# A change to a kernel

A Trainium2 kernel in Tile. Each change is traced through the code before it is run; then its result is given, and at the end why.

## The reference

~~~python
import math
import jax, jax.numpy as jnp
from jax import lax
import numpy as np
D_MODEL = 2048
BATCH = 1
SEQ = 1024
DEPTH = 1
D_MIX = D_MODEL
SB_HEADS = 8
SB_HEAD_DIM = 128
SB_WIDTH = SB_HEADS * SB_HEAD_DIM
DF_HEADS = 8
DF_QK_DIM = 64
DF_V_DIM = 2 * DF_QK_DIM
DF_WIDTH = DF_HEADS * DF_V_DIM
ROPE_DIM = DF_QK_DIM // 4
ROPE_THETA = 500000.0
PLE_DIM = 256
Q_BLOCK = 128
NORM_EPS = 1e-6
SUBLN_EPS = 1e-5
LAMBDA_STD = 0.1
IN_SIZES = (SB_WIDTH, SB_WIDTH, SB_WIDTH, SB_WIDTH,
            DF_HEADS * 2 * DF_QK_DIM, DF_HEADS * 2 * DF_QK_DIM,
            DF_WIDTH, DF_WIDTH)
IN_COLS = sum(IN_SIZES)
kernel_name = "hybrid_stickbreak_diffattn_ple"
def rmsnorm(x, g, eps=NORM_EPS):
    xf = x.astype(jnp.float32)
    y = xf * lax.rsqrt(jnp.mean(xf * xf, axis=-1, keepdims=True) + eps)
    return (y * g.astype(jnp.float32)).astype(x.dtype)
def partial_rope(x, pos):
    half = ROPE_DIM // 2
    inv_freq = ROPE_THETA ** (-jnp.arange(0, ROPE_DIM, 2, dtype=jnp.float32) / ROPE_DIM)
    ang = pos.astype(jnp.float32)[:, None] * inv_freq[None, :]
    cos = jnp.cos(ang)[:, None, None, :].astype(x.dtype)
    sin = jnp.sin(ang)[:, None, None, :].astype(x.dtype)
    x1 = x[..., :half]
    x2 = x[..., half:ROPE_DIM]
    rot = jnp.concatenate([x1 * cos - x2 * sin, x2 * cos + x1 * sin], axis=-1)
    return jnp.concatenate([rot, x[..., ROPE_DIM:]], axis=-1)
def stick_breaking_attention(q, k, v):
    B, S, H, Dh = q.shape
    nb = S // Q_BLOCK
    scale = Dh ** -0.5
    kpos = jnp.arange(S)
    qb = q.reshape(B, nb, Q_BLOCK, H, Dh).transpose(1, 0, 2, 3, 4)
    def block(args):
        qi, bi = args
        z = jnp.einsum('bqhd,bkhd->bhqk', qi, k).astype(jnp.float32) * scale
        qpos = bi * Q_BLOCK + jnp.arange(Q_BLOCK)
        mask = kpos[None, :] < qpos[:, None]
        log_not_beta = jnp.where(mask, -jax.nn.softplus(z), 0.0)
        later = lax.cumsum(log_not_beta, axis=3, reverse=True) - log_not_beta
        w = jnp.where(mask, jnp.exp(jax.nn.log_sigmoid(z) + later), 0.0)
        return jnp.einsum('bhqk,bkhd->bqhd', w.astype(v.dtype), v)
    out = lax.map(block, (qb, jnp.arange(nb)))
    return out.transpose(1, 0, 2, 3, 4).reshape(B, S, H, Dh)
def differential_attention(q, k, v, lam):
    B, S, H, _, dq = q.shape
    nb = S // Q_BLOCK
    scale = dq ** -0.5
    kpos = jnp.arange(S)
    qb = q.reshape(B, nb, Q_BLOCK, H, 2, dq).transpose(1, 0, 2, 3, 4, 5)
    def block(args):
        qi, bi = args
        s = jnp.einsum('bqhcd,bkhcd->bhcqk', qi, k).astype(jnp.float32) * scale
        qpos = bi * Q_BLOCK + jnp.arange(Q_BLOCK)
        mask = kpos[None, :] <= qpos[:, None]
        pr = jax.nn.softmax(jnp.where(mask, s, -jnp.inf), axis=-1)
        a = pr[:, :, 0] - lam * pr[:, :, 1]
        return jnp.einsum('bhqk,bkhd->bqhd', a.astype(v.dtype), v)
    out = lax.map(block, (qb, jnp.arange(nb)))
    return out.transpose(1, 0, 2, 3, 4).reshape(B, S, H, v.shape[-1])
def setup_inputs(seed: int = 0) -> dict:
    key = jax.random.key(seed)
    ks = jax.random.split(key, 16)
    f32 = jnp.float32
    nrm = lambda k, shape, scale: jax.random.normal(k, shape, f32) * scale
    return {
        "x": nrm(ks[0], (BATCH, SEQ, D_MODEL), 1.0),
        "p": nrm(ks[1], (DEPTH, BATCH, SEQ, PLE_DIM), 1.0),
        "norm_mix_g": 1.0 + nrm(ks[2], (DEPTH, D_MODEL), 0.02),
        "w_in": nrm(ks[3], (DEPTH, D_MODEL, IN_COLS), D_MODEL ** -0.5),
        "lambda_q1": nrm(ks[4], (DEPTH, DF_QK_DIM), LAMBDA_STD),
        "lambda_k1": nrm(ks[5], (DEPTH, DF_QK_DIM), LAMBDA_STD),
        "lambda_q2": nrm(ks[6], (DEPTH, DF_QK_DIM), LAMBDA_STD),
        "lambda_k2": nrm(ks[7], (DEPTH, DF_QK_DIM), LAMBDA_STD),
        "subln_g": 1.0 + nrm(ks[8], (DEPTH, DF_V_DIM), 0.02),
        "w_out": nrm(ks[9], (DEPTH, D_MIX, D_MODEL), D_MIX ** -0.5),
        "norm_ple_g": 1.0 + nrm(ks[10], (DEPTH, D_MODEL), 0.02),
        "w_ple_gate": nrm(ks[11], (DEPTH, D_MODEL, D_MODEL), D_MODEL ** -0.5),
        "w_ple_proj": nrm(ks[12], (DEPTH, PLE_DIM, D_MODEL), PLE_DIM ** -0.5),
        "norm_final_g": 1.0 + nrm(ks[13], (D_MODEL,), 0.02),
    }
def reference(x, p, norm_mix_g, w_in, lambda_q1, lambda_k1, lambda_q2, lambda_k2, subln_g,
              w_out, norm_ple_g, w_ple_gate, w_ple_proj, norm_final_g):
    B, S, _ = x.shape
    pos = jnp.arange(S)
    split_at = [int(v) for v in np.cumsum(IN_SIZES)[:-1]]
    h = x
    for i in range(DEPTH):
        lambda_init = 0.8 - 0.6 * math.exp(-0.3 * i)
        hn = rmsnorm(h, norm_mix_g[i])
        proj = hn @ w_in[i]
        sb_q, sb_k, sb_v, sb_g, df_q, df_k, df_v, df_g = jnp.split(proj, split_at, axis=-1)
        sb_shape = (B, S, SB_HEADS, SB_HEAD_DIM)
        sb_out = stick_breaking_attention(sb_q.reshape(sb_shape), sb_k.reshape(sb_shape),
                                          sb_v.reshape(sb_shape)).reshape(B, S, SB_WIDTH)
        qk_shape = (B, S, DF_HEADS, 2, DF_QK_DIM)
        dq = partial_rope(df_q.reshape(qk_shape), pos)
        dk = partial_rope(df_k.reshape(qk_shape), pos)
        lam = (jnp.exp(jnp.sum(lambda_q1[i] * lambda_k1[i]).astype(jnp.float32))
               - jnp.exp(jnp.sum(lambda_q2[i] * lambda_k2[i]).astype(jnp.float32))
               + lambda_init)
        df_out = differential_attention(dq, dk, df_v.reshape(B, S, DF_HEADS, DF_V_DIM), lam)
        df_out = rmsnorm(df_out, subln_g[i], SUBLN_EPS) * (1.0 - lambda_init)
        df_out = df_out.reshape(B, S, DF_WIDTH)
        mixed = jnp.concatenate([sb_out * jax.nn.silu(sb_g), df_out * jax.nn.silu(df_g)], axis=-1)
        h = h + mixed @ w_out[i]
        gate = jax.nn.sigmoid(rmsnorm(h, norm_ple_g[i]) @ w_ple_gate[i])
        h = h + gate * (p[i] @ w_ple_proj[i])
    return rmsnorm(h, norm_final_g)
_drawn_inputs = setup_inputs
def setup_inputs(seed=0):
    import zlib
    import numpy as np
    out = dict(_drawn_inputs(seed))
    spreads = {}
    factors = {'norm_mix_g': 3.93,
     'lambda_k1': 6.312,
     'lambda_q2': 6.707,
     'subln_g': 69.371,
     'norm_ple_g': 200.0,
     'norm_final_g': 21.283,
     'p': 3.172,
     'w_ple_gate': 4.517,
     'w_ple_proj': 3.175}
    for name, (base, spread) in spreads.items():
        noise = np.random.default_rng([zlib.crc32(name.encode()), seed]).standard_normal(out[name].shape)
        drawn = base * np.exp(spread * noise) if base else spread * noise
        out[name] = __import__('jax').numpy.asarray(drawn.astype(out[name].dtype))
    for name, factor in factors.items():
        out[name] = (out[name] * factor).astype(out[name].dtype)
    return out
~~~

## The kernel

This version passes the check below. Parts that the changes do not touch are left out, as marked.

~~~python
import math
from collections import deque
from contextlib import ExitStack
from functools import partial
import numpy as np
import concourse.bass as bass
import concourse.tile as tile
from concourse import mybir
from concourse import bacc as _bacc
from concourse.bass_utils import run_bass_kernel_spmd
F32 = mybir.dt.float32
F32R = mybir.dt.float32r
BF16 = mybir.dt.bfloat16
AF = mybir.ActivationFunctionType
ALU = mybir.AluOpType
AX = mybir.AxisListType
P = 128
D = 2048
S = 1024
HALF = 512
NK = D // P
H = 8
SB_SCALE = 128.0 ** -0.5
# ... lines 24 to 29 stand in the diff
TURN = 76
LAG = 15
# ... lines 32 to 37 stand in the diff
ROPE = (1.5, 5, 7, 8.5, 12, 14, 15.5), (1.5, 13, 14.5, 16, 19.5, 21.5, 23)
LAM0 = 0.8 - 0.6 * math.exp(0.0)
NEG = -1.0e30
def build(nc, tc, ap):
    with ExitStack() as ctx:
        _body(ctx, nc, tc, ap)
def _body(ctx, nc, tc, ap):
    PSUM = bass.MemoryType.PSUM
    const = ctx.enter_context(tc.tile_pool(name="const", bufs=1))
    xp = ctx.enter_context(tc.tile_pool(name="xp", bufs=1))
    wp = ctx.enter_context(tc.tile_pool(name="wp", bufs=2))
    ev = ctx.enter_context(tc.tile_pool(name="ev", bufs=1))
    pp = ctx.enter_context(tc.tile_pool(name="pp", bufs=2, space=PSUM))
    dram = ctx.enter_context(tc.tile_pool(name="dram", bufs=1, space=bass.MemoryType.DRAM))
    V, G, A, T = nc.vector, nc.gpsimd, nc.scalar, nc.tensor
# ... lines 53 to 57 left out
    lamv = ev.tile([P, 4, 64], F32, name="lamv", tag="sm", bufs=5)
# ... lines 59 to 71 left out
    def consts_late():
# ... lines 73 to 76 left out
        V.tensor_tensor(lam, lsum[:, 0:1], lsum[:, 1:2], op=ALU.subtract)
        V.tensor_scalar(lam, lam, LAM0, None, op0=ALU.add)
    lastadd, lastx, lastw, lastsig = [None], [None], [None], [None]
    def rstd_from(ms, scale, eps_t, eps, out, t):
        A.activation(out, ms, AF.Ln, bias=eps_t[:, 0:1], scale=scale)
        A.activation(out, out, AF.Exp, scale=-0.5)
        V.scalar_tensor_tensor(t, ms, eps / scale, out, op0=ALU.add, op1=ALU.mult)
        V.scalar_tensor_tensor(t, t, -0.5 * scale, out, op0=ALU.mult, op1=ALU.mult)
        V.scalar_tensor_tensor(out, t, 1.5, out, op0=ALU.add, op1=ALU.mult)
    class SumSq:
        def __init__(self, pool, tag, bufs=1, sq=("sq", 2)):
            self.sq = sq
            self.acc = pool.tile([P, HALF], F32, name="ssq", tag=tag, bufs=bufs)
            self.first = True
            self.tail = []
        def add(self, t, eng=G):
            if self.first:
                A.activation(self.acc, t, AF.Square)
                self.first = False
            else:
                s = ev.tile([P, HALF], F32, name="sq", tag=self.sq[0], bufs=self.sq[1])
                A.activation(s, t, AF.Square)
                lastadd[0] = eng.tensor_tensor(self.acc, self.acc, s, op=ALU.add)
        def add_last(self, ts):
            for t in ts:
                s = ev.tile([P, HALF], F32, name="sq", tag="sq", bufs=2)
                A.activation(s, t, AF.Square)
                self.tail.append(s)
        def rstd(self, pool, tag):
            ps = pp.tile([P, HALF], F32, name="ssps", tag="t")
            n = len(self.tail)
            T.matmul(ps, ones, self.acc, start=True, stop=n == 0)
            for i, s in enumerate(self.tail):
                T.matmul(ps, ones, s, start=False, stop=i == n - 1)
            out = pool.tile([P, HALF], F32, name="rstd", tag=tag, bufs=1)
            rstd_from(ps, 1.0 / NK, eps6, EPS, out, self.acc)
            return out
    def split_scaled(kt, src, gcol, place=None):
        place = kt if place is None else place
        h = xp.tile([P, HALF], F32R, name=f"xh{kt}", tag=f"xh{place}")
        l = xp.tile([P, HALF], F32R, name=f"xl{kt}", tag=f"xl{place}")
        if gcol is None:
            lastx[0] = A.copy(h, src)
            V.tensor_tensor(l, src, h.bitcast(F32), op=ALU.subtract)
        else:
            lastx[0] = A.activation(h, src, AF.Copy, scale=gcol)
            V.scalar_tensor_tensor(l, src, gcol, h.bitcast(F32), op0=ALU.mult, op1=ALU.subtract)
        return h, l
    def wprep(wsrc, pc, half, hd, by_halves=False, later=False):
        raw = wp.tile([P, 2, 2, 2, P], F32, name="wraw", tag="wraw", bufs=2)
        hi = wp.tile([P, 2, 2, 2, P], F32R, name="whi", tag="whi")
        lo = wp.tile([P, 2, 2, 2, P], F32R, name="wlo", tag="wlo")
        keep = wlo_d[hd, pc]
        def low(o):
            V.tensor_tensor(lo[:, o], raw[:, o], hi[:, o].bitcast(F32), op=ALU.subtract)
# ... lines 132 to 138 stand in the diff
        def part(o):
            lastw[0] = nc.sync.dma_start(raw[:, o], wsrc[pc][:, o])
            if later:
                return
            split(o)
        part(slice(0, 1 if by_halves else 2))
        if later:
            return hi, lo, partial(split, slice(0, 2))
        return hi, lo, partial(part, slice(1, 2))
    class Stream:
        def __init__(self):
            units = [(ap["w_in"][hd], half, hd) for half in (1, 0) for hd in ORDER]
            self.todo = deque((w, pc, half, hd) for w, half, hd in units for pc in range(4))
            self.ready = deque()
        def prep(self, **kw):
            hi, lo, second = wprep(*self.todo.popleft(), **kw)
            self.ready.append((hi, lo))
            return second
        def take(self):
            if not self.ready:
                self.prep()
            r = self.ready.popleft()
# ... lines 161 to 163 left out
    class Side:
        def __init__(self):
# ... lines 166 to 168 left out
            self.wlo = 3
        def add(self, steps):
            self.q = sorted(self.q + [(self.now + t, fn) for t, fn in steps], key=lambda e: e[0])
        def tick(self):
            self.now += 1
            while self.q and self.q[0][0] < self.now:
                self.q.pop(0)[1]()
        def later(self, dt, fn):
            if self.written:
                self.add([(dt - 1, fn)])
# ... lines 179 to 184 stand in the diff
        if acc is None:
            acc = [pp.tile([P, HALF], F32, name=f"acc{c}", tag="acc", bufs=2) for c in range(2)]
        for pc in range(4):
            if mid and pc in mid:
                mid[pc]()
            hi, lo = stream.take()
            for c in range(2):
                for j in range(4):
                    k2, kh = j // 2, j % 2
                    xh, xl = X[pc * 2 + k2 + 8 * kh]
                    first = pc == 0 and j == 0
                    last = pc == 3 and j == 3
                    T.matmul(acc[c], hi[:, k2, kh, c, :], xh, start=first, stop=False)
                    T.matmul(acc[c], hi[:, k2, kh, c, :], xl, start=False, stop=False)
                    T.matmul(acc[c], lo[:, k2, kh, c, :], xh, start=False, stop=last)
                    side.tick()
        return acc
    mixed_d = dram.tile([2, NK, P, HALF], F32, name="mixed_d", tag="mixed_d")
    comb_d = dram.tile([2, 4, 4, P, HALF], F32, name="comb_d", tag="comb_d")
    xcomb_d = dram.tile([4, 4, P, HALF], F32, name="xcomb_d", tag="xcomb_d")
    vgpart_d = dram.tile([NVG, P, HALF], F32, name="vgpart_d", tag="vgpart_d")
    vg_d = dram.tile([2, 2, NVG, P, HALF], F32, name="vg_d", tag="vg_d")
    h_d = dram.tile([2, NK, P, HALF], F32, name="h_d", tag="h_d")
    part_d = dram.tile([8, P, HALF], F32, name="part_d", tag="part_d")
    half_d = dram.tile([2, NK, P, HALF], F32, name="half_d", tag="half_d")
    k_d = dram.tile([2 * H, P, 2 * HALF], F32R, name="k_d", tag="k_d")
    kl_d = dram.tile([H, P, HALF], F32R, name="kl_d", tag="kl_d")
    v_d = dram.tile([2 * H, P, 2 * HALF], F32R, name="v_d", tag="v_d")
    KA = [[(H + 4 * ph + i, 4 * ph + i) for i in range(4)] for ph in range(2)]
    def mixed(half, hd, t):
        ph, second, i = hd % H // 4, hd < H, hd % 4
        S1, S2, S3, S4 = [comb_d[ph, j, i] for j in range(4)]
        if half == 1 or second:
            nc.sync.dma_start(mixed_d[half, hd], t)
        if half == 1:
            n = ev.tile([P, HALF], F32, name="neg", tag="xt", bufs=4)
# ... lines 221 to 234 left out
    def attention(at, pz, half, hd, q, qz, K, KL, VV, sg, vg, rcol):
        sb = hd < H
# ... lines 237 to 247 left out
        def scores(c, rb):
            z = pz.tile([P, S], F32, name="z", tag="z")
            rs = slice(rb * P, rb * P + P)
            for ki, k in enumerate(K):
# ... lines 252 to 329 left out
        def values():
# ... lines 331 to 338 left out
            def low():
                V.tensor_tensor(v[:, 1], vps, v[:, 0].bitcast(F32), op=ALU.subtract)
                if half == 1:
                    G.dma_start(v_d[hd], v.rearrange("p a b c -> p (a b c)"))
# ... lines 343 to 356 left out
        def parts(pr, g, tp, wh, wl):
# ... lines 358 to 365 left out
            def high():
# ... lines 367 to 369 left out
            def low():
                if g == 0:
                    V.tensor_tensor(lead[:, 1], tp[:, 0, 0:P], lead[:, 0].bitcast(F32), op=ALU.subtract)
                V.tensor_tensor(wl[:, o, :], tp[:, o, :], wh[:, o, :].bitcast(F32), op=ALU.subtract)
            side.later(1, high)
            side.later(2, low)
        def mix(pr, g):
# ... lines 377 to 420 left out
            def low():
                both, sq, sqh = sqs[0]
                sql = ev.tile([P, HALF], F32R, name="sql", tag="xt", bufs=4)
                V.tensor_tensor(sql, sq, sqh.bitcast(F32), op=ALU.subtract)
                sqs[0] = both, sq, sqh, sql
            side.later(3, squared)
            side.later(5, low)
        def norm():
# ... lines 429 to 435 left out
            def step():
# ... lines 437 to 440 left out
                mixed(half, hd, sg)
            side.later(1, roots)
            side.later(4, step)
        n0 = nb // 2
        n1 = n0 - 1
        gap = GAP[half]
        if sb:
            b = TURN + LAG - 64
            ss, t0, t1, tv = [[b - 2 + 8 * rb] for rb in range(4)], b + 15, b + (36 if half else 32), 23
        else:
            t0 = TURN - 32
            ss = [[t0 - 20 + 8 * rb + 4 * c for c in range(2)] for rb in range(4)]
            t1, tv = t0 + 17, t0 - 4
        steps = [(t, partial(weights, rb, c)) for rb, ts in enumerate(ss) for c, t in enumerate(ts)]
        steps.append((tv, values))
        for pr, t, n in ((0, t0, n0), (1, t1, n1)):
            for g in range(n):
                if g:
                    steps.append((t + gap * g, partial(mix, pr, g - 1)))
                steps.append((t + gap * g, partial(turn, pr, g)))
            steps.append((t + gap * n, partial(mix, pr, n - 1)))
        if not sb:
            steps.append((t0 - 21.5, partial(A.preload_act_table_set, LOGS)))
            steps.append((t0 + 12, partial(A.preload_act_table_set, SIGS)))
            if half == 0 and hd == ORDER[-2]:
                steps.append((t0 + 42.4, partial(A.preload_act_table_set, LOGS)))
            steps.append((t0 + 44.5, norm))
        return steps
    with tc.tile_pool(name="at", bufs=2) as at, tc.tile_pool(name="pz", bufs=2, space=PSUM) as pz:
# ... lines 470 to 473 left out
        PLACE = {
            "A11": [("x", kt) for kt in KT[0:4]],
            "A12": [("x", kt) for kt in KT[4:8]],
# ... lines 477 to 482 left out
        WRING = [("wp", "whi"), ("at", "bt"), ("wp", "wlo"), ("at", "bt"), ("wp", "whi"), ("at", "bt"), ("wp", "wlo"),
                 ("at", "st"), ("at", "cs"), ("at", "st")]
        def ftile():
            return ev.tile([P, HALF], F32, name="hc", tag="f", bufs=4)
        class Seven:
            def __init__(self, w, n):
                self.w = w
                self.units = [(ph, u) for ph in range(2) for u in range(n)]
                self.wq, self.XC, self.T = {}, {}, {}
                self.made, self.late, self.slot = [], 0, 0
# ... lines 493 to 499 stand in the diff
                    hi = xp.tile([P, HALF], F32R, name=f"c{nm}h", tag=f"xh{t}")
                    lo = xp.tile([P, HALF], F32R, name=f"c{nm}l", tag=f"xl{t}")
                    return hi, lo
                hl = at.tile([P, 2, HALF], F32R, name=f"c{nm}", tag=t, bufs=2)
                return hl[:, 0, :], hl[:, 1, :]
            def split(self, nm, i, hi, lo, gain=None, raw=None, apart=False):
                raw = lo.bitcast(F32) if raw is None else raw
                if gain is None:
                    A.copy(hi, raw)
                else:
                    A.activation(hi, raw, AF.Copy, scale=gain)
                def low():
                    if gain is None:
                        V.tensor_tensor(lo, raw, hi.bitcast(F32), op=ALU.subtract)
                    else:
                        V.scalar_tensor_tensor(lo, raw, gain, hi.bitcast(F32), op0=ALU.mult, op1=ALU.subtract)
                    self.XC[nm, i] = hi, lo
                if apart:
                    self.soon.append((self.slot + 1, low))
                else:
                    low()
            def product(self, u, ph, nm, o, start, tick=False):
                wh, wl = self.wq.pop((u, ph, nm))
# ... lines 523 to 530 left out
            def load(self, u, parts=((0, slice(0, 4 * P)), (1, slice(0, 4 * P))), between=None):
                raw = wp.tile([P, 2, 4 * P], F32, name="wraw", tag="wraw", bufs=2)
                hi = wp.tile([P, 2, 4 * P], F32R, name="wfh", tag="whi")
                lo = wp.tile([P, 2, 4 * P], F32R, name="wfl", tag="wlo")
                for i, nm in enumerate(("A11", "A12")):
                    self.wq[u, 0, nm] = hi[:, i], lo[:, i]
                def fetch(k, f):
                    self.lastw = nc.sync.dma_start(raw[:, k, f], self.w(u, 0, k)[:, 0, f])
# ... lines 539 to 542 left out
                def cast(k=slice(0, 2), f=slice(0, 4 * P)):
                    A.copy(hi[:, k, f], raw[:, k, f])
                    V.tensor_tensor(lo[:, k, f], raw[:, k, f], hi[:, k, f].bitcast(F32), op=ALU.subtract)
                return cast, fetch
            def begin(self):
                rawt = [wp.tile([P, 2, 4 * P], F32, name="wraw", tag="wraw", bufs=2) for _ in range(2)]
                self.B = {11: rawt[0][:, 0], 12: rawt[0][:, 1], 21: rawt[1][:, 0], 22: rawt[1][:, 1]}
                self.b22 = ev.tile([P, 4 * P], F32, name="b22", tag="ssq")
                self.todo = []
                for n, (ph, u) in enumerate(self.units):
                    for nm, fn in self.sources(n):
                        self.todo.append(((u, ph, nm), nm == "S4", fn, partial(self.wload, n + 2, 22) if nm == "S4" else None))
            def wload(self, n, *bs):
# ... lines 556 to 559 left out
                elif n < len(self.units):
# ... lines 561 to 566 left out
            def diff(self, nm, tag, a, b):
                t = at.tile([P, 4 * P], F32, name=nm, tag=tag)
                V.tensor_tensor(t, a, b, op=ALU.subtract)
                self.T[nm] = t
                return t
            def sources(self, n):
# ... lines 573 to 586 left out
                own = [("A11", lambda: self.B[11]), ("A12", lambda: self.B[21])] if ph else []
                return own + [("S2", t2), ("S1", lambda: self.T["T1"]), ("S3", t3), ("S4", lambda: b22_), ("A22", t4)]
            def whigh(self):
# ... lines 590 to 593 left out
                src = fn()
                pool, tag = WRING[i % len(WRING)]
                if pool == "wp":
                    t = wp.tile([P, 2, 4 * P], F32R, name="wpr", tag=tag)
                else:
                    t = at.tile([P, 2, 4 * P], F32R, name="wpr", tag=tag, bufs=BUFS.get(tag, 2))
                if minus:
                    A.activation(t[:, 0], src, AF.Copy, scale=-1.0)
                else:
                    A.copy(t[:, 0], src)
                self.made.append((src, t))
            def wlow(self):
# ... lines 606 to 610 left out
                src, t = self.made[i]
                self.made[i] = None
                if minus:
                    V.scalar_tensor_tensor(t[:, 1], src, -1.0, t[:, 0].bitcast(F32), op0=ALU.mult, op1=ALU.subtract)
                else:
                    V.tensor_tensor(t[:, 1], src, t[:, 0].bitcast(F32), op=ALU.subtract)
                self.wq[key] = t[:, 0], t[:, 1]
                if then:
                    then()
            def flush(self):
# ... lines 621 to 623 left out
                while self.soon:
                    self.slot += 1
                    self.due()
            def due(self):
                fns = [fn for n, fn in self.soon if n <= self.slot]
                self.soon = [e for e in self.soon if e[0] > self.slot]
                for fn in fns:
                    fn()
            def step(self):
                self.slot += 1
                if self.slot not in self.pause:
                    self.whigh()
                    self.wlow()
                if self.slot in self.extra:
# ... lines 638 to 643 stand in the diff
                        self.xq.remove(e)
                        e[1]()
            def prod(self, u, ph, nm, o, start):
                self.product(u, ph, nm, o, start, tick=self.ticks and bool(side.q))
                if u == 7 and self.ended:
                    for k in range(4):
                        del self.XC[nm, k]
                self.after(u, ph, nm)
                self.step()
        gv = Seven(lambda u, ph, k: ap["w_vg"][u, ph, k], NVG)
        man2 = tc.manual_schedule(engines={V.engine, A.engine})
        man2.__enter__()
        gneg = ev.tile([P, NK], F32, name="gneg", tag="zm", bufs=1)
# ... lines 657 to 661 left out
        raw1 = [at.tile([P, 2, HALF], F32, name="x1", tag=t, bufs=BUFS.get(t, 2)) for t in ("bt", "bt", "bt", "st")]
        raw2 = [at.tile([P, 2, HALF], F32, name="x2", tag=t, bufs=BUFS.get(t, 2)) for t in ("cs", "st")]
        raw2 = [[t[:, 0, :], t[:, 1, :]] for t in raw2] + [[ev.tile([P, HALF], F32, name="xt", tag="xt", bufs=4) for _ in range(2)] for _ in range(2)]
        def load1(c, i):
            nc.sync.dma_start(raw1[i][:, c, :], xsrc(1, KX[0][i][c]))
        def split1(c, i):
            nm = ("A11", "A12")[c]
            gv.split(nm, i, *gv.places(PLACE[nm][i], nm), gain=gcol(KX[0][i][c]), raw=raw1[i][:, c, :])
# ... lines 670 to 675 left out
        def combine(i):
            ka, kb = KX[0][i]
            (a2, b2), (a1, b1) = raw2[i], (raw1[i][:, 0, :], raw1[i][:, 1, :])
            def one():
                gv.split("A22", i, *gv.places(PLACE["A22"][i], "A22"), gain=gcol(kb), raw=b2)
# ... lines 681 to 683 left out
            return [one, two, lambda: V.tensor_tensor(a2, a2, a1, op=ALU.subtract),
                    lambda: V.scalar_tensor_tensor(a1, a1, gneg[:, ka:ka + 1], b2, op0=ALU.mult, op1=ALU.add),
                    lambda: V.scalar_tensor_tensor(b1, b1, gneg[:, kb:kb + 1], a1, op0=ALU.mult, op1=ALU.add)]
        def divide(nm, i):
            raw = {"S1": raw2[i][1], "S3": raw2[i][0], "S2": raw1[i][:, 0, :], "S4": raw1[i][:, 1, :]}[nm]
            gv.split(nm, i, *gv.places(PLACE[nm][i], nm), gain=gcol(KX[0][i][0]) if nm == "S3" else None, raw=raw)
# ... lines 690 to 695 left out
        cast0, fetch0 = gv.load(0, parts[:2], xloads)
        cast1, fetch1 = gv.load(1, parts1)
# ... lines 698 to 772 left out
        def visit(i):
            ka, kb = KX[1][i]
            t = {(hf, c): ev.tile([P, HALF], F32, name="xv", tag="xt", bufs=4) for hf in range(2) for c in range(2)}
# ... lines 776 to 780 left out
            def one():
# ... lines 782 to 784 left out
                V.tensor_tensor(a2, a2, a1, op=ALU.subtract)
# ... lines 786 to 793 left out
        def spare():
            if not spares:
                t = at.tile([P, 2, HALF], F32, name="spare", tag="qz")
                spares.extend([t[:, 0, :], t[:, 1, :]])
            return spares.pop(0)
        def load_x(nm, i):
            hi, lo = gv.places(PLACE[nm][i], nm)
            ka, kb = KX[1][i]
            src = {"A11": (1, ka), "A12": (1, kb), "A22": (0, kb)}.get(nm)
            if src:
                raw = spare()
                with tc.issue_after(gv.lastw.ins):
                    nc.sync.dma_start(raw, xsrc(*src))
                return partial(gv.split, nm, i, hi, lo, gcol(src[1]), raw, True)
            nc.sync.dma_start(lo.bitcast(F32), xcomb_d[("S1", "S2", "S3", "S4").index(nm), i])
            return partial(gv.split, nm, i, hi, lo, gcol(ka) if nm == "S3" else None, None, True)
        ssa = [ev.tile([P, HALF], F32, name="ssa", tag=f"rstd{hf}", bufs=1) for hf in range(2)]
        def squares(n):
            ts = []
            for j in range(4):
                t = spare()
                A.dma_start(t, xsrc(j % 2, 2 * n + j // 2))
                ts.append(t)
# ... lines 817 to 823 left out
            return partial(some_of, 0), partial(some_of, 2)
        X1 = {}
        def load_x1(i):
# ... lines 827 to 830 left out
            def fn():
                A.activation(hi, lo.bitcast(F32), AF.Copy, scale=gcol(kt))
                gv.lastx = V.scalar_tensor_tensor(lo, lo.bitcast(F32), gcol(kt), hi.bitcast(F32), op0=ALU.mult, op1=ALU.subtract)
                X1[kt] = hi, lo
            return fn
        def after(u, ph, nm):
            if u < NVG - 1:
                return
            if ph == 0:
                gv.xq.extend((gv.slot + 2, load_x(nm, i)) for i in range(4))
            elif nm in ("S2", "S4"):
# ... lines 842 to 847 stand in the diff
            nm, o_, t, hf, blk = ("A22", b, s1, 0, 0) if first else ("S4", c, u2, 1, 1)
            prod(u, ph, nm, o_, False)
            o = ftile()
            V.tensor_tensor(o, o_, t, op=ALU.add)
            vput(o, ph, hf, blk, u)
        late = deque(partial(divide, "S4", i) for i in (2, 3))
        prev = None
        for ph in range(2):
            for u in range(NVG):
                last = ph == 1 and u == NVG - 1
                early = ph == 0 and u in s1s
                s1 = s1s.pop(u) if early else ev.tile([P, HALF], F32, name="s1", tag="sq", bufs=2)
                if ph:
                    a = pp.tile([P, HALF], F32, name="pa", tag="acc", bufs=2)
                    prod(u, ph, "A11", a, True)
                    A.copy(s1, a)
                    if prev:
                        rest_of(prev, True)
                elif not early:
                    nc.sync.dma_start(s1, vgpart_d[u])
                if ph == 0 and u % 3 == 0 and u < NVG - 1:
                    b, c = [pp.tile([P, HALF], F32, name="pb", tag="acc", bufs=2) for _ in range(2)]
                else:
                    b = pz.tile([P, 2, HALF], F32, name="pbc", tag="z")[:, 0, :]
                    c = pp.tile([P, HALF], F32, name="pc", tag="t")
# ... lines 873 to 875 left out
                while late:
                    late.popleft()()
                def p2():
                    prod(u, ph, "A12", a, False)
                    o = ftile()
                    A.copy(o, a)
# ... lines 882 to 887 left out
                if ph:
                    rest_of(prev, False)
                    if last:
                        u3 = p3()
                        c = pz.tile([P, 2, HALF], F32, name="pc", tag="z")[:, 0, :]
# ... lines 893 to 906 left out
                if ph and u % 2 == 0:
                    gv.xq.extend((gv.slot + 3, fn) for fn in squares(u // 2))
                if ph and u < 8:
                    A.dma_start(h_d[1, KT[8 + u]], xsrc(1, KT[8 + u]))
                if ph == 0 and u < 4:
                    gv.xq.extend((gv.slot + 3, fn) for fn in visit(u))
                if ph == 0 and u in (4, 5, 6):
                    gv.xq.extend((gv.slot + 3, load_x(nm, i)) for i in ((0,), (1,), (2, 3))[u - 4] for nm in ("A11", "A12"))
        piece0 = stream.prep(later=True)
# ... lines 916 to 920 left out
        side.written = True
        side.add([(t, gv.xq.popleft()[1]) for t in GVT[-len(gv.xq):]])
# ... lines 923 to 950 left out
        wide.append(ev.tile([P, S], BF16, name="wide", tag="sq", bufs=2))
        G.memset(wide[0][:, P:], 0.0)
        G.dma_start(wide[0][:, 0:P], ap["masks"][:, 1, :])
        wide.append(at.tile([P, 5 * P], F32, name="wide3", tag="st"))
# ... lines 955 to 970 left out
        SUMS = "S1", "S2", "S3", "S4"
        def load_operand(ph, nm, i, eng=nc.sync):
            hi, lo = op.places(("at", "qz") if ph == 0 and nm == "A22" and i > 1 else PLACE[nm][i], nm)
            a, b = KA[ph][i]
            src = {"A11": mixed_d[1, a], "A12": mixed_d[1, b], "A22": mixed_d[0, b]}.get(nm)
            if src is None:
                src = comb_d[ph, SUMS.index(nm), i]
# ... lines 978 to 981 left out
        GPLACE = {"A11": XP[0:4] + AT[4:8], "A12": XP[4:12], "S2": AT[0:4] + AT[8:12], "S1": XP[12:16] + AT[4:8], "S4": XP[4:12],
                  "S3": XP[0:4] + AT[0:4], "A22": XP[12:16] + XP[8:12]}
        NEXT = {"A11": [("A11", 0, 4)], "S3": [("A11", 4, 3)], "S1": [("A12", 0, 4)], "A22": [("A12", 4, 3)]}
        GNEXT = {("A11", 1): [("S1", 4)], ("A12", 0): [("S4", 0)], ("A12", 1): [("S4", 4)],
                 ("S2", 1): [("S3", 4)], ("S1", 1): [("A22", 0)], ("S4", 1): [("A22", 4)]}
        ssh = {}
        def gate_operand(nm, i, eng):
            hi, lo = op.places(GPLACE[nm][i], "g" + nm)
            src = {"A11": h_d[1, i], "A12": h_d[1, i + 8], "A22": h_d[0, i + 8]}.get(nm)
            if src is None:
                src = hcomb_d[SUMS.index(nm), i]
            gain = {"A11": i, "A12": i + 8, "A22": i + 8, "S3": i}.get(nm)
            if gain is not None:
                gain = gvec[:, 1, gain:gain + 1]
            eng.dma_start(lo.bitcast(F32), src)
            return partial(op.split, "g" + nm, i, hi, lo, gain, apart=True)
        def gate_loads(nm, i0, n=4, eng=nc.sync):
            e = [(op.slot + (3 if nm in ("A11", "A12") else GLAT.get(nm, 2)), gate_operand(nm, i0 + j, eng)) for j in range(n)]
            if nm == "A11" and i0 > 3:
                xq.extendleft(reversed(e))
            else:
                xq.extend(e)
# ... lines 1004 to 1009 left out
        def row_squares(hf, o):
            t = ev.tile([P, HALF], F32, name="rsq", tag=f"rstd{place[0]}", bufs=1)
            place[0] = 1 - place[0]
            A.activation(t, o, AF.Square)
            if not kept:
                kept.append((hf, t))
                return
            h0, t0 = kept.pop()
            if h0 != hf:
                add_squares(2 * h0, t0)
                kept.append((hf, t))
                return
            def add():
                V.tensor_tensor(t, t, t0, op=ALU.add)
                add_squares(2 * hf, t)
            op.soon.append((op.slot + 1, add))
# ... lines 1026 to 1029 left out
        def put(o, ph, hf, ch):
            if ph:
                G.dma_start(h_d[hf, ch], o)
                op.soon.append((op.slot + 2, partial(row_squares, hf, o)))
            else:
                G.dma_start(h_d[hf, ch], o, accum_op=ALU.add)
        def after(u, ph, nm):
            if u == 7 and ph == 0:
                op.xq.extend((op.slot + 2, load_operand(1, nm, i)) for i in range(4))
            elif u == 7:
                op.calm = True
                for e in NEXT.get(nm, ()):
                    gate_loads(*e)
        op.after = after
        op.extra = 8, 12
        prod, product, wload, xq = op.prod, op.product, op.wload, op.xq
        def operands(nm, *at_):
            for i, (t0, t1) in enumerate(at_):
# ... lines 1048 to 1080 stand in the diff
            operands("A22", (87, 101), (88, 104), (72, 107), (103, 110))
            side.add([(86.5, begun)])
            side.add([(92.5, op.whigh), (93.5, led), (94.5, led), (92.5, led)])
        def begun():
            op.begin()
            op.wload(0, 11, 12, 22, 21)
            op.wload(1, 22)
        def led():
            op.whigh()
            op.wlow()
        cs = rope_of(1)
        side.add([(24, partial(scale_rope, 1, cs)), (26, partial(rcol_of, 1)), (28, partial(rcol_of, 0))])
        qzt = at.tile([P, 2, HALF], F32R, name="qz", tag="qz")
        G.memset(qzt.bitcast(F32), 0.0)
        for half in (1, 0):
            X = X0 if half == 0 else X1
            for hd in ORDER:
                sb = hd < H
                def f32t(nm):
                    return ev.tile([P, HALF], F32, name=nm, tag="f", bufs=4)
                vg = []
                def load_vg(vg=vg, hd=hd, half=half):
                    for i in range(2):
                        vg.append(f32t(("vf", "gf")[i]))
                        nc.sync.dma_start(vg[i], vg_d[half, i, hd])
                rstd = ssa[half]
                qk = {}
                if half == 1 and hd == ORDER[-1]:
                    def swap(pc):
                        for i, kt in enumerate((pc * 2, pc * 2 + 8, pc * 2 + 1, pc * 2 + 9)):
                            side.add([((5, 6, 13, 14)[i], load_x0(kt))])
                    side.add([(8 * pc + 7, partial(swap, pc)) for pc in range(4)])
                def store_k(hd=hd, qk=qk, half=half):
                    if half == 1:
                        G.dma_start(k_d[hd].rearrange("p (a b) -> p a b", a=2), qk[1][:, :, 0:HALF])
                        if hd >= H:
                            G.dma_start(kl_d[hd - H], qk["kl"][:, 0, :])
                sg = at.tile([P, HALF], F32, name="sg", tag="sg", bufs=3)
                def normed(i, vg=vg, rstd=rstd):
                    V.tensor_tensor(vg[i], vg[i], rstd, op=ALU.mult)
                def gate(sg=sg, vg=vg):
                    A.activation(sg, vg[1], AF.Sigmoid)
                def gated(sg=sg, vg=vg):
                    V.tensor_tensor(sg, sg, vg[1], op=ALU.mult)
                acc = [pp.tile([P, HALF], F32, name=f"acc{c}", tag="acc", bufs=2) for c in range(2)]
                if sb:
# ... lines 1127 to 1133 stand in the diff
                            V.tensor_tensor(f, acc[c], rstd, op=ALU.mult)
                        qk[c] = t
                        def low():
# ... lines 1137 to 1144 stand in the diff
                    def taken(c, acc=acc, qk=qk, store_k=store_k, cs=cs):
                        f, sw = f32t("qk"), f32t("sw")
                        if c == 0:
                            t = at.tile([P, 2, HALF], F32R, name="q", tag="q")
                            other = qk["qz"] = qzt
                        else:
                            t = at.tile([P, 2, HALF + P], F32R, name="k", tag="k")
                            other = qk["kl"] = at.tile([P, 2, HALF], F32R, name="kl", tag="st")
                        A.copy(f, acc[c])
                        qk[c] = t
                        rows = [(slice(64 * b, 64 * b + 64), slice(64 - 64 * b, 128 - 64 * b)) for b in range(2)]
                        def high():
                            for b, (r, ro) in enumerate(rows):
                                A.copy(t[r, b, :HALF], f[r])
                                if c == 0:
                                    A.copy(other[r, b, :], f[r])
                                else:
                                    A.copy(t[ro, b, :HALF], f[r])
                        def low(b):
                            r, ro = rows[b]
                            if c == 0:
                                V.tensor_tensor(t[ro, b, :], f[r], t[r, b, :].bitcast(F32), op=ALU.subtract)
                                return
                            V.tensor_tensor(other[r, 0, :], f[r], t[r, b, :HALF].bitcast(F32), op=ALU.subtract)
                            for rr in (r, ro):
                                V.tensor_tensor(t[rr, b, HALF:], f[r, 3 * P:], t[r, b, 3 * P:HALF].bitcast(F32), op=ALU.subtract)
                            if b:
                                store_k()
                        steps = [lambda: V.stream_shuffle(sw, f, SWAP),
# ... lines 1174 to 1176 left out
                                 high, partial(low, 0), partial(low, 1)]
                        side.add(zip(ROPE[c], steps))
                side.add([(28, partial(taken, 0)), (31, partial(taken, 1))])
                unit(X, acc=acc)
                q, k, qz, KL = qk[0], qk[1], qk.get("qz"), qk.get("kl")
                K = [k]
                VV = []
                if half == 0:
                    k2 = at.tile([P, 2, HALF], F32R, name="k2", tag="k2")
                    v2 = at.tile([P, 2, 4, P], F32R, name="v2", tag="v2")
                    def load_kv(k2=k2, v2=v2, KL=KL, hd=hd):
                        G.dma_start(k2.rearrange("p a b -> p (a b)"), k_d[hd])
                        if hd >= H:
                            G.dma_start(KL[:, 1, :], kl_d[hd - H])
                        G.dma_start(v2.rearrange("p a b c -> p (a b c)"), v_d[hd])
                    side.add([(9, load_kv)])
                    K.append(k2)
                    VV.append(v2)
                side.add([(t, fn) for t, fn in zip((6, 17, 18, 26, 27.5) if sb else (24, 36, 37, 57, 58.5),
                                                   (load_vg, partial(normed, 0), partial(normed, 1), gate, gated))])
                side.add(attention(at, pz, half, hd, q, qz, K, KL, VV, sg, vg, rcols[half]))
                if half == 1 and hd == ORDER[-2]:
                    cs = rope_of(0)
                    side.add([(27, partial(scale_rope, 0, cs))])
                if hd >= H:
                    for kt in (2 * (hd - H), 2 * (hd - H) + 1):
                        if half == 0 and kt in KT[8:]:
                            continue
                        with tc.issue_after(lastw[0].ins):
                            nc.sync.dma_start(h_d[1 - half, kt], xsrc(1 - half, kt))
        for u in range(0, 8, 2):
            for nm in ("A11", "A12"):
                if nm == "A11":
                    aa = []
                for i in range(2):
                    if nm == "A11":
                        aa.append(pp.tile([P, HALF], F32, name="pa", tag="acc", bufs=2))
# ... lines 1214 to 1223 left out
        op.ticks = True
# ... lines 1225 to 1228 left out
        raws = {}
# ... lines 1230 to 1233 left out
                w = wp.tile([P, 2, 4 * P], F32, name="wraw", tag="wraw", bufs=2)
# ... lines 1235 to 1240 left out
                w = wp.tile([P, 2, 4 * P], F32, name="wraw", tag="wraw", bufs=2)
# ... lines 1242 to 1246 left out
                w = wp.tile([P, 2, 4 * P], F32, name="wraw", tag="wraw", bufs=2)
# ... lines 1248 to 1255 left out
        def second_places():
            for n, (ks, b) in enumerate((ks, b) for ks in range(2) for b in (12, 11, 22, 21)):
                raws[1, ks, b] = xp.tile([P, 4 * P], F32, name="wraw3", tag=f"x{'hl'[n % 2]}{KT[n // 2]}")
# ... lines 1259 to 1360 left out
        for ph in range(2):
            for u in range(8):
# ... lines 1363 to 1366 left out
                early = ph == 0 and u in s1s
# ... lines 1368 to 1381 left out
                    c = pp.tile([P, HALF], F32, name="pc", tag="t")
# ... lines 1383 to 1410 left out
                    c = pz.tile([P, 2, HALF], F32, name="pc", tag="z")[:, 0, :]
# ... lines 1412 to 1430 left out
        for b in (12, 11, 22, 21):
            raws[0, 0, b] = ev.tile([P, 4 * P], F32, name="wraw2", tag="xt", bufs=4)
# ... lines 1433 to 1460 left out
        def load_sums(half, tags):
            r = []
            for i, (pool, tag, n) in enumerate(tags):
                r.append(pool.tile([P, HALF], F32, name="sums", tag=tag, bufs=n))
# ... lines 1465 to 1560 left out
            parts2[u] = pz.tile([P, 2, HALF], F32, name="pc", tag="z")[:, 0, :], w
# ... lines 1562 to 1605 left out
        def load_q(u):
            r = []
            for i in range(2):
                r.append(xp.tile([P, HALF], F32, name="qt", tag=f"x{'hl'[i]}{KT[4 + u % 4]}"))
# ... lines 1610 to 1698 left out
        def partly(u, nm, tq, between=None):
# ... lines 1700 to 1768 left out
        def turned(ps, k, j):
            for i, (u, c) in enumerate(BLOCKS[k]):
                src = qs[u][c] if u > 5 else hpair[u][:, c, :]
# ... lines 1772 to 1928 left out
~~~

## The check

Each version is built for the chip and then run in the instruction-level simulator with its race detector on. The run must end, and the outputs must be finite and agree with the reference within bounds. A version can fail by a data race, a semaphore race, a deadlock, NaN or inf, wrong values, a read of memory that it has not written, or a refusal by the build. The simulator fills memory that was never written with NaN and refuses most reads of bytes that still belong to an earlier tile. Tile gives a tile its slot at its first write; tiles of one tag take their slots in the order in which the code first writes them, while other ready work may be reordered; a deadlock over slots is found when the kernel is built. The race detector takes semaphore waits and drains, with what follows from them, as order. Queue order serves between TensorE's matmuls and transposes, except in the row-tile case below; on another engine it does not order a compute instruction's write after an earlier compute instruction's read, whatever the distance. It also counts as data races, when nothing orders them, two engines on one PSUM bank and 32-partition quadrant, reads included; two matmuls from different row tiles of one tiling mode into one bank and quadrant; and two Pool instructions in which different Q7 cores both read or both write the same 16 partitions, the cores being counted from each operand's start partition. A wait on an engine's compute instruction covers its earlier compute instructions. Most reads of SBUF or PSUM bytes last written under another tensor's name are refused, padding included.

## Change 1, to the kernel above

~~~diff
--- before.py
+++ after.py
@@ -24,6 +24,7 @@
 DF_SCALE = 64.0 ** -0.5
 ORDER = [hd for j in range(8) for hd in (H + j, j)]
 NVG = 2 * H
+EARLY = ORDER[-2:]
 KT = [2 * pc + k2 + 8 * kh for pc in range(4) for k2 in range(2) for kh in range(2)]
 EPS = 1e-6
 SUB_EPS = 1e-5
@@ -32,6 +33,7 @@
 GAP = 4, 6
 PRIO = 300
 GVX = (22, 27), (80, 85)
+CHORE = 36
 GVT = 1, 2, 3, 4, 5, 6, 7, 8, 14, 15, 16, 17
 GLAT = {'S4': 4, 'S1': 4, 'S2': 4}
 DF = 1, 1.5, 4, 5.5
@@ -132,7 +134,7 @@
             nc.sync.dma_start(keep[:, o].bitcast(F32), lo[:, o].bitcast(F32))
         def split(o):
             side.later(1, lambda: A.copy(hi[:, o], raw[:, o]))
-            if half == 0:
+            if half == 0 or hd in EARLY:
                 nc.sync.dma_start(lo.bitcast(F32), keep.bitcast(F32))
             else:
                 side.later(side.wlo, partial(low, o))
@@ -179,6 +181,7 @@
             else:
                 fn()
     wlo_d = dram.tile([2 * H, 4, P, 2, 2, 2, P], F32R, name="wlo_d", tag="wlo_d")
+    wout_d = dram.tile([8, 2, 2, P, HALF], F32R, name="wout_d", tag="wout_d")
     stream = Stream()
     side = Side()
     def unit(X, acc=None, mid=None):
@@ -493,7 +496,7 @@
                 self.xq = deque()
                 self.after = None
                 self.soon, self.ended, self.calm = [], {}, False
-                self.extra, self.pause, self.ticks = (), (), False
+                self.extra, self.pause, self.ticks, self.chore = (), (), False, None
             def places(self, place, nm):
                 where, t = place
                 if where == "x":
@@ -638,6 +641,8 @@
                     self.whigh()
                     self.wlow()
                 self.due()
+                if self.chore:
+                    self.chore(self.slot)
                 for _ in range(3 if len(self.xq) > 8 and not self.calm else 2):
                     e = next((e for e in self.xq if e[0] <= self.slot), None)
                     if e:
@@ -842,6 +847,33 @@
                 gv.xq.extend((gv.slot + 2, load_x1(i + (4 if nm == "S4" else 0))) for i in range(4))
         gv.after = after
         gv.extra, gv.pause = GVX
+        early = deque()
+        for u in range(8):
+            early.extend((ap["w_out"][u, 0, k][:, 0], wout_d[u, k, 0], wout_d[u, k, 1]) for k in range(2))
+        for hd in EARLY:
+            for pc in range(4):
+                early.extend((ap["w_in"][hd][pc][:, o].rearrange("p a b c -> p (a b c)"), None, wlo_d[hd, pc][:, o].rearrange("p a b c -> p (a b c)")) for o in range(2))
+        work = []
+        def chore(slot):
+            if slot < CHORE or slot % 3 == 2 and not work:
+                return
+            if slot % 3 == 0 and early:
+                src, hi_d, lo_d = early.popleft()
+                raw = ev.tile([P, HALF], F32, name="craw", tag="xt", bufs=4)
+                nc.sync.dma_start(raw, src)
+                work.append([raw, hi_d, lo_d])
+            elif slot % 3 == 1 and work:
+                raw = work[0][0]
+                hi, lo = [ev.tile([P, HALF], F32R, name=nm, tag="xt", bufs=4) for nm in ("chi", "clo")]
+                A.copy(hi, raw)
+                V.tensor_tensor(lo, raw, hi.bitcast(F32), op=ALU.subtract)
+                work[0][0] = hi, lo
+            elif slot % 3 == 2:
+                (hi, lo), hi_d, lo_d = work.pop()
+                if hi_d is not None:
+                    nc.sync.dma_start(hi_d.bitcast(F32), hi.bitcast(F32))
+                nc.sync.dma_start(lo_d.bitcast(F32), lo.bitcast(F32))
+        gv.chore = chore
         prod = gv.prod
         def rest_of(st_, first):
             u, ph, b, c, s1, u2 = st_
@@ -1048,33 +1080,27 @@
                 def load(i=i, lag=t1 - t0):
                     side.add([(lag, load_operand(0, nm, i))])
                 side.add([(t0, load)])
-        def weights_first(u, t0, t1):
+        def weights_first(u, t0, pool, tags):
             def load():
-                raw = wp.tile([P, 2, 4 * P], F32, name="wraw", tag="wraw", bufs=2)
-                for k in range(2):
-                    nc.sync.dma_start(raw[:, k], ap["w_out"][u, 0, k][:, 0])
-                hl = []
-                def cast(k):
-                    if not hl:
-                        hl.extend(wp.tile([P, 2, 4 * P], F32R, name=f"wf{nm}", tag=f"w{nm}") for nm in ("hi", "lo"))
-                    hi, lo = hl
-                    A.copy(hi[:, k], raw[:, k])
-                    def low():
-                        V.tensor_tensor(lo[:, k], raw[:, k], hi[:, k].bitcast(F32), op=ALU.subtract)
-                        op.wq[u, 0, ("A11", "A12")[k]] = hi[:, k], lo[:, k]
-                    side.later(1, low)
-                side.add([(t1 - t0 + 1.5 * k, partial(cast, k)) for k in range(2)])
+                hl = [pool.tile([P, 2, 4 * P], F32R, name=f"wf{nm}", tag=t, bufs=2) for nm, t in zip(("hi", "lo"), tags)]
+                for i in range(2):
+                    nc.sync.dma_start(hl[i].bitcast(F32), wout_d[u, :, i].bitcast(F32).rearrange("k p n -> p k n"))
+                for k, nm in enumerate(("A11", "A12")):
+                    op.wq[u, 0, nm] = hl[0][:, k], hl[1][:, k]
             side.add([(t0, load)])
         def last_steps():
             operands("A11", (8.5, 13), (8.6, 15), (9.5, 21), (9.6, 23))
-            weights_first(0, 17.5, 24.5)
+            raws, high = ("wraw", "wraw"), ("whi", "wlo")
+            weights_first(0, 21.5, wp, raws)
             operands("A12", (17.6, 29), (17.7, 31), (18.5, 35), (18.6, 37))
-            weights_first(1, 24.6, 31)
+            weights_first(1, 25, wp, high)
             operands("S2", (28.5, 42), (23.6, 41), (29.5, 59), (29.6, 62))
-            for u in range(2, 8, 2):
-                t = 8 * u - 16
-                weights_first(u, 28.5 + t, 43.0 + t)
-                weights_first(u + 1, 36.5 + t, 47.5 + t)
+            weights_first(2, 33, wp, high)
+            weights_first(3, 45, wp, raws)
+            weights_first(4, 49, wp, high)
+            weights_first(5, 61, wp, high)
+            weights_first(6, 66, at, ("st", "st"))
+            weights_first(7, 77, wp, high)
             operands("S4", (33.5, 62), (38.5, 70), (42.5, 73), (45.5, 75))
             operands("S1", (57.5, 70), (58, 73), (58.5, 76), (75.5, 85))
             operands("S3", (76, 88), (89.5, 97), (89.6, 99), (86.5, 95))
@@ -1127,7 +1153,8 @@
                     def taken(c, acc=acc, qk=qk, rstd=rstd, store_k=store_k):
                         if c == 0:
                             t = at.tile([P, 2, HALF], F32R, name="q", tag="q")
-                            f = acc[0]
+                            f = f32t("qk")
+                            A.copy(f, acc[c])
                         else:
                             t = at.tile([P, 2, HALF + P], F32R, name="k", tag="k")
                             f = f32t("qk")
@@ -1137,8 +1164,8 @@
                             V.tensor_tensor(t[:, 1, :HALF], f, t[:, 0, :HALF].bitcast(F32), op=ALU.subtract)
                             if c:
                                 store_k()
-                        side.later(1 if c else 0.6, lambda: A.copy(t[:, 0, :HALF], f))
-                        side.later(2 if c else 1, low)
+                        side.later(1, lambda: A.copy(t[:, 0, :HALF], f))
+                        side.later(2, low)
                     if half == 0 and hd == ORDER[-1]:
                         last_steps()
                 else:
~~~

### Trace

1. Hunks in order.
   - `EARLY = ORDER[-2:]` = (15, 7), and `CHORE = 36`: constants.
   - `wprep.split`: the low part comes from `wlo_d` for half 0 and now also for EARLY heads in half 1. Touches wp tag `wlo` and DRAM `wlo_d`.
   - `wout_d`: new DRAM tile, [8, 2, 2, P, HALF] F32R.
   - `Seven`: a `chore` field, called with `self.slot` from `step`.
   - The chore block: deque `early`, list `work`, function `chore`. Touches ev tag `xt` (4 buffers), `wout_d` and `wlo_d`.
   - `weights_first`: loads hi/lo from `wout_d` into wp `wraw`, wp `whi`/`wlo` and at `st`, at new times.
   - stick-breaking `taken(0)`: q goes through an `f` tile instead of PSUM `acc[0]`; delays become 1 and 2.

2. Shapes of the chore. `ap["w_out"][u, 0, k][:, 0]` formerly filled `raw[:, k]`, which is [P, 512], so it fits `craw` [P, HALF]. `w_in[hd][pc][:, o]` has the shape of `raw[:, o]`, [P,2,2,P] for integer o, and flattens to 512. The target `wlo_d[hd, pc][:, o]` flattens the same way. `A.copy` and `V.tensor_tensor` act on SBUF tiles, which is legal. The shapes close.

3. Amount of work. `early` starts with 8·2 = 16 w_out entries and 2·4·2 = 16 w_in entries, 32 in all. One entry should leave at each slot 36, 39, ..., 129, with its stores at 38, ..., 131. Phase 0 lists five sources per u and phase 1 adds `own`, giving seven, so about 80 + 112 = 192 slots would exist. The intended schedule has room.

4. `xt` ring. Each entry takes three tiles out of four: `craw`, `chi`, `clo`. Could a visit still hold all four at slot 36? `visit(u)` runs for u < 4 in phase 0 with steps due at `gv.slot + 3`. Five slots per u put the last near slot 23, drained two or three per slot, so it ends before 36 on that count. The tile traffic is plausible provided the chore body runs.

5. Does it run with the deque? `early = deque()` stands at eight spaces inside `_body`, under the `with`, which opens no scope. `def chore(slot)` never assigns `early`; it only reads it in `if slot % 3 == 0 and early:` and `early.popleft()`. It is therefore a closure over the variable of `_body`, looked up at each call. No default argument binds it.

6. Is that name assigned again in `_body`? In the gv loop that follows, at `for ph in range(2): for u in range(NVG):`, the line is `early = ph == 0 and u in s1s`. These loops sit at eight spaces in the same function, not inside a nested def. So the first trip rebinds the captured variable from a deque of 32 entries to a bool, before the trip's first `prod` and long before slot 36.

7. Running it by hand.
   - First trip (ph 0, u 0): `early` becomes True or False; the slot is below 36, so `chore` returns at `slot < CHORE`.
   - Slot 36 falls near u = 7. If 7 is not in `s1s`, `early` is False. The first branch fails, the second needs slot % 3 == 1, the third needs slot % 3 == 2; nothing happens.
   - Slot 37: `work` is empty, so no branch is taken. Slot 38: `slot % 3 == 2 and not work` returns.
   - Every phase 1 trip: `ph == 0` is False, so `early` is False and nothing is loaded or stored.
   - Last trip: the same. `work` stays empty throughout.

8. Could `early` be True at a slot divisible by three from 36 on? Then `early.popleft()` on a bool would raise while the kernel is being traced. The content of `s1s` is left out. Its tiles replace an `s1` of tag `sq` with two buffers, and other trips need that tag in between, which favours the first u's, below slot 36. That variant is possible but less likely.

9. Who else writes the bytes? `wout_d` appears as a destination only through `hi_d`/`lo_d` in `chore`. For EARLY heads, `wlo_d` was formerly written from `low` in half 1 by `nc.sync.dma_start(keep[:, o].bitcast(F32), lo[:, o].bitcast(F32))`. The changed condition `half == 0 or hd in EARLY` no longer schedules `low` for them. So `wlo_d[15]`, `wlo_d[7]` and all of `wout_d` have no writer.

10. Who reads them? In half 1, at the units for heads 15 and 7, `nc.sync.dma_start(lo.bitcast(F32), keep.bitcast(F32))` fetches them and `lo` feeds `T.matmul(acc[c], lo[...], xh, ...)`. Later `weights_first` fetches `wout_d[u, :, i]` for u 0 to 7. `wout_d` is a DRAM tile without a first write anywhere, and it would never receive a slot. These are reads of memory never written, certain on every schedule; values from it would be NaN in the simulator.

11. `weights_first` slots, briefly. The first products take 16 ticks per pair of u from tick 32. u 0 leaves `wraw` at 44 and u 3 enters at 45; u 1 leaves `whi`/`wlo` at 48 and u 4 enters at 49; u 2 leaves at 60 and u 5 enters at 61. For u 6 in `st`, `wide3` also has that tag; its last reader is left out, so this stays undecided.

12. `taken(0)`. The new `f` tile lives from tick 28 to 30 of its unit and k's from 31 to 33. Two tiles of the previous unit's v and gate may be held then, so four buffers suffice. `A.copy(f, acc[c])` is a ScalarE read of PSUM into SBUF, which the Trainium skill's PSUM page allows. This closes.

13. Weighing. The rebinding of `early` disables the whole preparation while its consumers remain. The earliest consequence on the printed code is a read of never-written DRAM (`wlo_d` for head 15, `wout_d` with no write at all). NaN on the way is the same fault if such a read is let through; a Python error is the rarer variant of step 8. The forecast is a refused read of unwritten memory.

Verdict before the run: it reads memory that it has not written, or goes out of bounds (chance of passing: 3 in 100).

### Result

The version produced NaN or inf.

~~~text
NonfiniteError: wlo_d_86 has 131072 nan elements, 100%
~~~

## Trying a fix

Steps 6, 9 and 10 found this fault: `wlo_d_86` is `wlo_d`, and 131072 = 128·2·2·2·128 is one whole `keep` piece of an `EARLY` head. `chore` must keep the deque when the loop rebinds `early`; binding it at definition serves, and protects `work` likewise.

~~~diff
--- before.py
+++ after.py
@@ -855,5 +855,5 @@
                 early.extend((ap["w_in"][hd][pc][:, o].rearrange("p a b c -> p (a b c)"), None, wlo_d[hd, pc][:, o].rearrange("p a b c -> p (a b c)")) for o in range(2))
         work = []
-        def chore(slot):
+        def chore(slot, early=early, work=work):
             if slot < CHORE or slot % 3 == 2 and not work:
                 return
~~~

The default arguments hold the 32-entry deque and the list, so slots 36 to 131 fill all of `wout_d` and the eight pieces for heads 15 and 7 before either is read. The preparation now runs for the first time: three of four `xt` tiles per entry, under a manual schedule whose left-out lines may hold others. The new places of `weights_first`, above all `st` for u 6, are also first exercised. The printed counts favour a pass. Chance of passing: 77 in 100.

The patched version passed the check.

The pass confirms that binding the deque in `def chore(slot, early=early, work=work):` cures the fault: the preparation runs and its stores are read back. It gives nothing up and adds no order. No printed line rebinds `work`, so that default is only a precaution. No run tested the `st` place for u 6 or the new `taken(0)` path alone, and the patched version was not run on a chip.

## Why change 1 failed

The deciding rule is Python's late-bound closure, from the code: a nested function reads the enclosing variable's value at the call. Before the change, `low` made and stored the low parts for heads 15 and 7 in half 1, and did not use the deque `early`. The simulator's NaN fill makes the missing stores visible. On a chip the matmuls would use whatever bytes lay there, so results would be harmed (not run).

The trace in hindsight. Steps 6 and 9 decided it and hold. Step 13 forecast "a refused read of unwritten memory"; the result is given as NaN or inf, and the message is a count of NaN elements, which steps 10 and 13 had allowed for. Step 10's "it would never receive a slot" is a guess about `wout_d`; the message names only `wlo_d`. Step 8's doubt is settled: tracing finished, so no `popleft` on a bool was called. Steps 3, 4, 7, 8 and 11 lean on left-out product calls, `s1s` or ticks. The pass of the patched version settles the doubts about the `xt` ring and `st` slots for the simulator.

To carry over. When a nested function is added that reads a variable of a long enclosing function, check every later assignment to that name there before the calls, especially where another change has removed the old writer of the data.
